# A change to a kernel

A Trainium2 kernel in raw Bass. Each change is traced through the code before it is run; then its result is given, and at the end why.

## The inputs

From the reference program:

~~~python
D_MODEL = 1024
BATCH = 1
SEQ = 512
DEPTH = 1
N_MEM = 256
MIX_WIDTH = D_MODEL
DA_WIDTH = MIX_WIDTH // 2
CV_WIDTH = MIX_WIDTH - DA_WIDTH
DA_HEADS = 4
DA_VDIM = DA_WIDTH // DA_HEADS
DA_QKDIM = DA_VDIM // 2
ROT_DIM = DA_QKDIM // 4
ROPE_THETA = 500000.0
Q_BLOCK = 128
CV_KERNEL = 31
X_HEADS = 4
X_HEAD_DIM = D_MODEL // X_HEADS
D_FF = 2816
FFN_KERNEL = 3
EPS = 1e-6
Q_COLS = DA_HEADS * 2 * DA_QKDIM
K_COLS = DA_HEADS * 2 * DA_QKDIM
V_COLS = DA_HEADS * DA_VDIM
CV_COLS = 2 * CV_WIDTH
IN_COLS = Q_COLS + K_COLS + V_COLS + CV_COLS
SB_HEADS = 8
SB_HEAD_DIM = 128
SB_WIDTH = SB_HEADS * SB_HEAD_DIM
SB_BLOCK = 128
GDN_HEADS = 8
GDN_HEAD_DIM = 128
GDN_WIDTH = GDN_HEADS * GDN_HEAD_DIM
GDN_CONV = 4
GDN_CHUNK = 64
PEER_HEADS = 8
PEER_N_KEYS = 128
PEER_N_EXPERTS = PEER_N_KEYS * PEER_N_KEYS
PEER_D_KEY = 256
PEER_HALF = PEER_D_KEY // 2
PEER_TOPK = 16
PEER_TOKEN_BLOCK = 128
IN_WIDTH = 3 * SB_WIDTH + 3 * GDN_WIDTH + GDN_WIDTH + 2 * GDN_HEADS + 2 * D_MODEL
def setup_inputs(seed=0):
    out = dict(first_inputs(seed))
    for name, value in second_inputs(seed + 1).items():
        if name != "x":
            out[name + "_2"] = value
    return out
def setup_inputs(seed=0):
    import zlib
    import numpy as np
    out = dict(_drawn_inputs(seed))
    spreads = {}
    factors = {'subln_g': 3.09,
     'cv_ln_g': 3.518,
     'cv_ln_b': 3.933,
     'norm_cross_g': 8.0,
     'norm_mem_g': 7.666,
     'norm_ffn_g': 2.794,
     'mix_norm_w_2': 2.962,
     'sb_q_norm_w_2': 25.807,
     'sb_k_norm_w_2': 25.842,
     'gdn_out_norm_w_2': 15.914,
     'ffn_norm_w_2': 26.24}
    for name, (base, spread) in spreads.items():
        noise = np.random.default_rng([zlib.crc32(name.encode()), seed]).standard_normal(out[name].shape)
        drawn = base * np.exp(spread * noise) if base else spread * noise
        out[name] = __import__('jax').numpy.asarray(drawn.astype(out[name].dtype))
    for name, factor in factors.items():
        out[name] = (out[name] * factor).astype(out[name].dtype)
    return out
~~~

## The kernel

This version passes the check below. Parts that the changes do not touch are left out, as marked.

~~~python
import math
from contextlib import ExitStack
import numpy as np
import concourse.bass as bass
from concourse import mybir
P = 128
F32 = mybir.dt.float32
F32R = mybir.dt.float32r
U32 = mybir.dt.uint32
I32 = mybir.dt.int32
ALU = mybir.AluOpType
ACT = mybir.ActivationFunctionType
AX = mybir.AxisListType.X
D = 1024
S = 512
KB = D // P
TB = S // P
NMEM = 256
MB = NMEM // P
EPS = 1e-6
TAPS = 31
FFB = 2816 // P
NH2 = 8
GROUPS = 16
EARLY = 12
BESIDE = (1, 1, 1, 2, 2, 2, 2, 5)
LATE = GROUPS - EARLY
TG = S // 32
NEG = -1e30
CONSTS = {}
# ... lines 31 to 35 left out
N_CONST = _at
PARAMS = {}
# ... lines 38 to 44 left out
N_PARAM = _at
TILE = {}
# ... lines 47 to 50 left out
    TILE[_name] = _at
    _at += _n
N_TILES = _at
RAWS, HIS, LOS = 3, 3, 2
BANK, BEFORE_IN_BANK = [], []
# ... lines 56 to 64 left out
    def put(name, a):
        o, n = CONSTS[name]
        c[:, o:o + n] = a
# ... lines 68 to 94 left out
    def __init__(self, eng, sem):
        self.eng, self.sem, self.n = eng, sem, 0
    def __call__(self, ins):
        ins.then_inc(self.sem, 1)
        self.n = self.n + 1
        self.eng.wait_ge(self.sem, self.n)
class Side:
    def __init__(self, eng, sems, barrier_name, others):
        self.eng, self.sems = eng, sems
        self.n = {}
        self.phase, self.me, self.others = 0, barrier_name, others
    def wait(self, name, k=1):
        self.n[name] = self.n.get(name, 0) + k
        self.eng.wait_ge(self.sems(name), self.n[name])
    def at(self, name, value):
        if value > 0:
            self.eng.wait_ge(self.sems(name), value)
    def made(self, name):
        k = self.n.get("made " + name, 0)
        self.n["made " + name] = k + 1
        return k
    def prime(self, name, k=1):
        self.eng.drain().then_inc(self.sems(name), k)
    def arrive(self):
        self.phase += 1
        self.eng.drain().then_inc(self.sems(self.me), 1)
    def meet(self):
        self.arrive()
        for o in self.others:
            self.eng.wait_ge(self.sems(o), self.phase)
def build(nc, a, first=True, second=True):
    with ExitStack() as ctx:
        sem_of = {}
        def sems(name):
            if name not in sem_of:
                sem_of[name] = ctx.enter_context(nc.semaphore(name))
            return sem_of[name]
        def sb(name, shape, dt=F32, on=None):
            return (on or ctx).enter_context(nc.sbuf_tensor("sb_" + name, shape, dt))
        ps = [ctx.enter_context(nc.psum_tensor(f"bank{i}", [P, 512], F32)) for i in range(8)]
        cst = sb("consts", [P, N_CONST])
        par = sb("params", [P, N_PARAM])
        xT = sb("xT", [P, KB, S])
        hH = sb("hH", [P, KB, S], F32R)
# ... lines 139 to 146 left out
        def C(name, i=0, n=None):
            o, w = CONSTS[name]
            return cst[:, o + i:o + i + (n or w)]
        def PM(name, i=0, n=1):
            return par[:, PARAMS[name][0] + i:PARAMS[name][0] + i + n]
# ... lines 152 to 154 left out
        def over(spec, inner=()):
            with ExitStack() as e:
                got = {n: sb(n, s, d, on=e) for n, s, d in spec}
                for more in inner:
                    got.update(more())
            return got
        B = {}
# ... lines 162 to 191 left out
        W = a["weights"]
        ident, ones = C("ident"), C("ones")
        def tile_ready(E, t):
            E.eng.wait_ge(sems("tile_done"), t + 1)
        def emptied(E, t):
            E.eng.wait_ge(sems(f"bank_free{BANK[t]}"), BEFORE_IN_BANK[t] + 1)
        def empties(ins, t):
            ins.then_inc(sems(f"bank_free{BANK[t]}"), 1)
        def bank(t, w=S):
            return ps[BANK[t]][:, 0:w]
        def square(E, x, w=S, ready="sq_ready"):
            i = E.made("sq")
            E.at("sq_used", i - 3)
            nc.scalar.activation(sq[:, i % 4, 0:w], x, ACT.Square).then_inc(sems(ready), 1)
        def add_square(E, b):
            used = E.n.get("sq_used", 0)
            E.wait("sq_early")
            if b == 1:
                E.at("rb_ready", E.n["made diag"])
                v.tensor_tensor(dg[:, 0, :], sq[:, 0, :], sq[:, 1, :], ALU.add).then_inc(sems("sq_used"), 2)
            elif b:
                E.eng.wait_ge(sems("sq_used"), used + b)
                v.tensor_tensor(dg[:, 0, :], dg[:, 0, :], sq[:, b % 4, :], ALU.add).then_inc(sems("sq_used"), 1)
        def sum_added(E):
            E.at("var_ready", E.n.get("made norm", 0))
            E.n["made sq"] += KB - 1
            E.eng.wait_ge(sems("sq_used"), E.n["made sq"])
            for t in range(TB):
                nc.tensor.matmul(ps[2][:, t:t + 1], dg[:, 0, t * P:(t + 1) * P], ones[:, 0:1], start=(t == 0), stop=True,
                                 skip_group_check=True)
            E.made("norm")
            sum_block(E, False)
        def norm_act(E, groups, nk, src, nt=TB, split=False, squared=False, when=None, **_):
            w = nt * P
            for g in range(0 if squared else groups):
                for k in range(nk):
                    if when:
                        when(k)
                    square(E, src(g, k), w)
            root_act(E, groups * nt)
            if split:
                for g in range(groups):
                    for k in range(nk):
                        hi_part(E, split(g, k)[0], w)
        def root_act(E, m):
            E.wait("var_ready")
            nc.scalar.activation(st[:, 1, 0:m], st[:, 0, 0:m], ACT.Sqrt).then_inc(sems("std_ready"), 1)
        def sum_block(E, first, g=0, nt=TB):
            if first:
                E.at("var_ready", E.made("norm"))
            E.wait("sq_ready")
            i = E.made("sq")
            for t in range(nt):
                o = g * nt + t
                mm = nc.tensor.matmul(ps[2][:, o:o + 1], sq[:, i % 4, t * P:(t + 1) * P], ones[:, 0:1],
                                      start=(first and t == 0), stop=True, skip_group_check=True)
            mm.then_inc(sems("sq_used"), 1)
        def norm_pe(E, groups, nk, src, nt=TB, summed=False, **_):
            w = nt * P
            for g in range(0 if summed else groups):
                for k in range(nk):
                    sum_block(E, g == 0 and k == 0, g, nt)
            for g in range(groups):
                spread_pe(E, w)
        def spread_pe(E, w=S):
            i = E.made("rb")
            E.wait("diag_ready")
            E.at("rb_used", i - 1)
            nc.tensor.matmul(ps[3 + i % 2][:, 0:w], ones, dg[:, i % 2, 0:w],
                             start=True, stop=True).then_inc(sems("rb_ready"), 1)
        def norm_dve(E, chain, groups, nk, src, gain, scale, nt=TB, split=None, dst=None, each="lo_ready"):
            w = nt * P
            root_dve(E, chain, groups, nk, scale, nt)
            diagonal(E, 0, nt)
            held = []
            for g in range(groups):
                if g + 1 < groups:
                    diagonal(E, g + 1, nt)
                spread_out(E, g, nk, src, gain, w, split, dst, each, held)
        def root_dve(E, chain, groups, nk, scale, nt=TB):
            m = groups * nt
            v = nc.vector
            E.wait("sq_used", groups * nk)
            v.tensor_scalar(st[:, 0, 0:m], ps[2][:, 0:m], scale, EPS, ALU.mult, ALU.add).then_inc(sems("var_ready"), 1)
            E.wait("std_ready")
            chain(v.reciprocal(st[:, 2, 0:m], st[:, 1, 0:m]))
            chain(v.tensor_tensor(st[:, 3, 0:m], st[:, 2, 0:m], st[:, 2, 0:m], ALU.mult))
            chain(v.tensor_tensor(st[:, 3, 0:m], st[:, 3, 0:m], st[:, 0, 0:m], ALU.mult))
            chain(v.tensor_scalar(st[:, 3, 0:m], st[:, 3, 0:m], -0.5, 1.5, ALU.mult, ALU.add))
            chain(v.tensor_tensor(st[:, 4, 0:m], st[:, 2, 0:m], st[:, 3, 0:m], ALU.mult))
        def diagonal(E, g, nt=TB):
            i = E.made("diag")
            E.at("rb_ready", i - 1)
            nc.vector.tensor_tensor(dg[:, i % 2, 0:nt * P].rearrange("p (a b) -> p a b", b=P),
                                    ident.unsqueeze(1).to_broadcast([P, nt, P]),
                                    st[:, 4, g * nt:(g + 1) * nt].unsqueeze(2).to_broadcast([P, nt, P]),
                                    ALU.mult).then_inc(sems("diag_ready"), 1)
# ... lines 289 to 313 left out
        def spread_beside(b, at):
            return (2 * (b - at), 2 * (b - at) + 1) if at <= b < at + 4 else ()
        def norm_beside_pe(E, b, k, at=3):
            if k == 6:
                for g in range(4 * b, 4 * b + 4) if b < 2 else ():
                    sum_block(E, g == 0, g)
                for _ in spread_beside(b, at):
                    spread_pe(E)
        def norm_beside_act(E, b, src):
            for g in range(4 * b, 4 * b + 4) if b < 2 else ():
                square(E, src(g, 0))
        def norm_beside_dve(E, chain, b, groups, nk, src, gain, scale, dst, at=3):
            if b == 2:
                root_dve(E, chain, groups, nk, scale)
                diagonal(E, 0)
            for g in spread_beside(b, at):
                if g + 1 < groups:
                    diagonal(E, g + 1)
                spread_out(E, g, nk, src, gain, S, None, dst, None, None)
        def hi_part(E, H, w=S):
            E.wait("v_ready")
            i = E.made("v")
            nc.scalar.activation(H, tmp[:, i % 4, 0:w], ACT.Copy).then_inc(sems("hi_ready"), 1)
        def lo_part(E, what, w=S, name="lo_ready"):
            i, (H, L) = what
            E.wait("hi_ready")
            nc.vector.tensor_tensor(L, tmp[:, i % 4, 0:w], H.bitcast(F32), ALU.subtract).then_inc(sems(name), 1)
        HS = lambda g, k: (hH[:, k, :], hL[:, k, :])
        X = lambda g, k: xT[:, k, :]
        def main_norm(name):
            return dict(groups=1, nk=KB, src=X, gain=lambda g, k: PM(name, k), scale=1.0 / D, split=HS, each="h_ready")
        def beside(name, gain, scale):
            at = lambda g, k: B[name][:, g, :]
            return dict(groups=8, nk=1, src=at, dst=at, gain=gain, scale=scale)
        NORMS = {
# ... lines 349 to 369 left out
        def sb_in(first, kb):
            at = P * 2 if kb == TB - 1 else 0
            return ps[first + min(kb, 2)][:, at:at + qw[kb]]
# ... lines 373 to 376 left out
        G = [{}, {}]
# ... lines 378 to 382 left out
        LEVELS = 7
        X_BANK, Y_BANK = (6, 4), (7, 5)
        col = lambda x: slice(x * P, (x + 1) * P)
        def second_pe(E, products, products_and_sums, parts_ready, one_tile, turn, h_hi, h_lo):
            pe = E.eng
            norm_pe(E, **NORMS["mix2"])
            E.arrive()
            products("sb_qkv", 8, h_hi, h_lo, ready=parts_ready)
            def tiles_beside_norm(name, at=0, after=None, spread=3):
                for b in range(8):
                    one_tile(TILE[name] + at + b, h_hi, h_lo, ready=lambda k: norm_beside_pe(E, b, k, spread))
                    if after and b:
                        after(b - 1)
                if after:
                    after(7)
            def turn_values(b):
                emptied(E, TILE["sb_qkv"] + 16 + b)
                E.at("sbv_turned", b - 1)
                for t in range(TB):
                    mm = turn(ps[5 + b % 2][:, t * P:(t + 1) * P], B["sbv"][:, b, t * P:(t + 1) * P])
                mm.then_inc(sems("sbv_turn"), 1)
# ... lines 404 to 407 left out
            def sb_scores(h, kb):
                E.at("sb_L", 3 * h - min(kb, 2))
                E.at("sb_ls", 3 * h - min(kb, 2))
                mm = nc.tensor.matmul(sb_in(4, kb), B["sbk"][:, h, kb * P:(kb + 1) * P],
                                      B["sbq"][:, h, kb * P:S], start=True, stop=True)
                if kb < TB - 1:
                    mm.then_inc(sems("sb_z"), 1)
            def sb_sums(h, kb):
                E.at("sb_L", 3 * h + 3 - min(kb, 2))
                E.at("sb_la", 3 * h - min(kb, 2))
                mm = nc.tensor.matmul(sb_in(0, kb), C("low"), B["Lp"][:, offs[kb]:offs[kb] + qw[kb]],
                                      start=True, stop=True)
                for later in range(kb + 1, TB):
                    mm = nc.tensor.matmul(sb_in(0, kb)[:, P * (later - kb):], ones,
                                          B["Lp"][:, offs[later]:offs[later] + qw[later]],
                                          start=False, stop=True, skip_group_check=True)
                if kb < TB - 1:
                    mm.then_inc(sems("sb_S"), 1)
# ... lines 426 to 446 left out
            products("branch_sb", 8, lambda k: B["oH"][:, k, :], lambda k: B["oL"][:, k, :],
                     ready=lambda k: E.eng.wait_ge(sems("sb_o_parts"), k + 1))
            E.arrive()
            products("ba", 1, h_hi, h_lo)
# ... lines 451 to 532 left out
            products("branch_gdn", 8, lambda k: B["goH"][:, k, :], lambda k: B["goL"][:, k, :],
                     ready=lambda k: E.eng.wait_ge(sems("gz_done"), k + 1))
            E.arrive()
            products_and_sums("out2", ready=lambda k: E.wait("merged_parts"))
            norm_pe(E, summed=True, **NORMS["ffn2"])
            E.arrive()
# ... lines 539 to 542 left out
            def key_scores(u):
                tb, h = u // 8, u % 8
                E.at("tk_read", 2 * (u - 1))
                for c in range(2):
                    mm = pe.matmul(ps[2 + u % 2][:, c * P:(c + 1) * P], B["qp"][:, 2 * h + c, tb * P:(tb + 1) * P],
                                   B["keys"][:, 2 * h + c, :], start=True, stop=True)
                mm.then_inc(sems("tk_scores"), 1)
            def turn_slots(tb):
                E.at("slots_copied", 3 * tb)
                for c in range(3):
                    E.wait("tk_expert")
                    turn(ps[4 + c][:, 0:P], B["eg"][:, c]).then_inc(sems("slots_turned"), 1)
            n = 0
            key_scores(0)
# ... lines 557 to 579 left out
            def v_tile(t, z, group):
                one_tile(t, lambda k: B["pzH"][:, z, k, :], lambda k: B["pzL"][:, z, k, :],
                         ready=None if group is None else lambda k: E.at("pz_ready", 8 * group + k + 1))
# ... lines 583 to 593 left out
            E.meet()
        def second_act(E, eng, copy_tiles, squares_behind):
            if not first:
                eng.wait_ge(sems("x_in"), 16)
            def normed(k):
                if first and k < KB - 1:
                    E.wait("x_normed")
                elif first:
                    E.at("rb_used", 1 + 1 + 4 + 1 + 1 + 1 + 1)
            norm_act(E, when=normed, **NORMS["mix2"])
            E.meet()
            eng.dma_start(acts[0:8].rearrange("k p s -> p k s"), xT[:]).then_inc(sems("x_kept"), 16)
            copy_tiles("sb_qkv", 8, lambda b: B["sbq"][:, b, :])
            for at, name, norm in ((8, "sbk", "sb_q"), (16, "sbv", "sb_k")):
# ... lines 608 to 686 left out
            for b in range(8):
# ... lines 688 to 691 left out
                for g in spread_beside(b, 3):
                    E.eng.wait_ge(sems("gz"), g + 1)
                    act.activation(B["goH"][:, g, :], B["gq"][:, g, :], ACT.Copy).then_inc(sems("hi_ready"), 1)
            eng.dma_start(xT[:], acts[0:8].rearrange("k p s -> p k s")).then_inc(sems("x_back"), 16)
            for b in range(8):
                E.wait("merged")
                act.activation(hH[:, b, :], B["merged"][:, b, :], ACT.Copy).then_inc(sems("hi_ready"), 1)
            E.meet()
            squares_behind("out2")
# ... lines 701 to 706 left out
            def early_gelu(n):
                t, slot = t0 + n, n % 4
                tile_ready(E, t)
                E.at(f"spilled{slot}", 16 * (n // 4))
                act.activation(sq[:, slot, :], bank(t), ACT.Gelu).then_inc(sems(f"bank_free{BANK[t]}"), 1)
                emptied(E, t)
                eng.dma_start(acts[n], sq[:, slot, :]).then_inc(sems(f"spilled{slot}"), 16)
            def keep_slots(tb):
                for c in range(3):
                    E.wait("slots_turned")
                    act.activation(B["slots"][:, c, tb * P:(tb + 1) * P], ps[4 + c][:, 0:P], ACT.Copy).then_inc(sems("slots_copied"), 1)
# ... lines 718 to 767 left out
            def load_half(i, f):
                E.eng.wait_ge(sems("pz_v"), 8 * (LATE + i - 1) + 4 * f + 4)
                eng.dma_start(B["Gt"][:, :, 4 * f:4 * f + 4, :].rearrange("p g e t -> p g (e t)"), gh[i, f]).then_inc(sems(f"half_in{f}"), 16)
                eng.dma_start(B["Ga"][:, 4 * f:4 * f + 4, :], ah[i, f]).then_inc(sems(f"half_in{f}"), 16)
# ... lines 772 to 780 left out
        def second_dve(E, eng, chain, add_tiles):
            chain(v.tensor_scalar(sc[:, 5:6], PM("sbq"), P ** -0.5, None, ALU.mult))
            if not first:
                eng.wait_ge(sems("x_in"), 16)
            norm_dve(E, chain, **NORMS["mix2"])
            E.meet()
# ... lines 787 to 796 left out
            def output_lo(h):
                E.wait("sb_o_hi")
                v.tensor_tensor(B["oL"][:, h, :], ps[3][:, :], B["oH"][:, h, :].bitcast(F32), ALU.subtract).then_inc(sems("sb_o_parts"), 1)
            for h in range(NH2 + 1):
                if h < NH2:
                    E.wait("sb_t")
                    for m, o, i in parts:
                        z, t_z = ps[4 + m][:, i], sb_t[h % 2][:, o]
                        E.at("sb_S", 3 * h)
                        chain(v.scalar_tensor_tensor(out=B["Lp"][:, o], in0=z, scalar=0.0, in1=t_z, op0=ALU.max, op1=ALU.add))
                        v.scalar_tensor_tensor(out=t_z, in0=z, scalar=0.0, in1=t_z, op0=ALU.min, op1=ALU.subtract).then_inc(sems("sb_ls"), 1)
                        if m == 2:
                            d = slice(offs[3], offs[3] + P)
# ... lines 810 to 871 left out
            for tb in range(TB):
                ts = slice(tb * P, (tb + 1) * P)
                gs = lambda m, c: B["ga"][:, m, tb, 4 * c:4 * c + 4].unsqueeze(2).to_broadcast(bc)
                def next_level(c, lv):
                    g = G[c]
                    v.tensor_tensor(g["N"], g["LT"], wide(C("levels", lv * P, P)), ALU.mult).then_inc(sems("gd_N"), 1)
                for c in range(2):
# ... lines 879 to 884 left out
                    chain(v.tensor_tensor(g["X"], bank4(4), gs(2, c), ALU.subtract))
                    v.tensor_scalar(g["X"], g["X"], 0.0, None, ALU.min).then_inc(sems("gd_dT"), 1)
                    E.wait("gd_turned")
                    v.tensor_tensor(g["kw"], bank4(0), gs(6, c), ALU.mult).then_inc(sems("gd_kw"), 1)
# ... lines 889 to 930 left out
            def gated_lo(g):
                E.wait("hi_ready")
                v.tensor_tensor(B["goL"][:, g, :], B["gq"][:, g, :], B["goH"][:, g, :].bitcast(F32), ALU.subtract).then_inc(sems("gz_done"), 1)
            for b in range(8):
                norm_beside_dve(E, chain, b, at=2, **NORMS["gdn"])
                for g in spread_beside(b, 2):
# ... lines 937 to 940 left out
                    emptied(E, TILE["z"] + g)
                    v.tensor_tensor(B["gq"][:, g, :], B["gq"][:, g, :], xT[:, g, :], ALU.mult).then_inc(sems("gz"), 1)
            gated_lo(6)
            gated_lo(7)
            def merged_lo(b):
                E.wait("hi_ready")
                v.tensor_tensor(hL[:, b, :], B["merged"][:, b, :], hH[:, b, :].bitcast(F32), ALU.subtract).then_inc(sems("merged_parts"), 1)
            for b in range(8):
                t = TILE["branch_gdn"] + b
# ... lines 950 to 1023 left out
            for g in range(LATE):
                E.eng.wait_ge(sems("gates_in"), 16 * g + 16)
                for e in range(9):
                    n = 8 * g + e
                    if e < 8:
                        emptied(E, t0 + e)
                        E.at("pz_ready", n - 3 if e >= 4 else 8 * g)
                        v.tensor_tensor(by_tg(tmp[:, e % 4, :]), by_tg(sq[:, e % 2, :]), B["Gt"][:, :, e, :],
# ... lines 1032 to 1036 left out
                for d in range(8):
                    t = t0 + 8 + d
                    tile_ready(E, t)
                    empties(v.tensor_tensor(xT[:, d, :], xT[:, d, :], bank(t), ALU.add), t)
                t0 += 16
            def early_group(i, z):
                for e in range(9):
                    if i is not None and e < 8:
                        t = t0 + 8 * i + e
                        tile_ready(E, t)
                        empties(v.tensor_tensor(xT[:, e, :], xT[:, e, :], bank(t), ALU.add), t)
                    if z is None:
                        continue
                    m = 8 * (LATE + z) + e
                    if e < 8:
                        E.eng.wait_ge(sems(f"half_in{e // 4}"), 32 * (z + 1))
                        E.at("pz_ready", m - 3)
                        if e == 0:
                            tile_ready(E, t0 + 8 * (z - 2) + 7)
                        v.tensor_tensor(by_tg(tmp[:, e % 4, :]), by_tg(B["Ga"][:, e, :]), B["Gt"][:, :, e, :],
                                        ALU.mult).then_inc(sems("pz_v"), 1)
                    if e >= 1:
                        E.eng.wait_ge(sems("pz_hi"), m)
                        v.tensor_tensor(B["pzL"][:, (z + 1) % 2, e - 1, :], tmp[:, (e - 1) % 4, :],
                                        B["pzH"][:, (z + 1) % 2, e - 1, :].bitcast(F32), ALU.subtract).then_inc(sems("pz_ready"), 1)
            for z in range(EARLY + 1):
                early_group(z - 1 if z else None, z if z < EARLY else None)
            E.meet()
        ENGINES = ("pe", "act", "dve")
        def side(eng, me):
            return Side(eng, sems, f"{me}_idle", [f"{o}_idle" for o in ENGINES if o != me])
        @block.sync
        def _(sp):
            sp.dma_start(cst[:], a["consts"]).then_inc(sems("consts_in"), 16)
            sp.dma_start(par[:], a["params"]).then_inc(sems("consts_in"), 16)
            if first:
                sp.dma_start(B["memT"][:], a["memT"].rearrange("(k p) t -> p k t", p=P)).then_inc(sems("mem_in"), 16)
            sp.dma_start(xT[:], a["xT"].rearrange("(k p) t -> p k t", p=P)).then_inc(sems("x_in"), 16)
            for t in range(N_TILES):
                if t >= RAWS:
                    sp.wait_ge(sems("weights_lo"), t - RAWS + 1)
                sp.dma_start(raw[:, t % RAWS, :], W[t]).then_inc(sems(f"raw_in{t % RAWS}"), 16)
        @block.gpsimd
        def _(pool):
            for t in range(N_TILES):
                pool.wait_ge(sems(f"raw_in{t % RAWS}"), 16 * (t // RAWS) + 16)
                if t >= HIS:
                    pool.wait_ge(sems("tile_done"), t - HIS + 1)
                nc.gpsimd.tensor_scalar(wH[:, t % HIS, :], raw[:, t % RAWS, :], 1.0, 0.0, ALU.mult, ALU.add).then_inc(
                    sems("weights_hi"), 1)
                pool.wait_ge(sems("weights_hi"), t + 1)
                if t >= LOS:
                    pool.wait_ge(sems("tile_done"), t - LOS + 1)
                nc.gpsimd.tensor_tensor(wL[:, t % LOS, :], raw[:, t % RAWS, :], wH[:, t % HIS, :].bitcast(F32),
                                        ALU.subtract).then_inc(sems("weights_lo"), 1)
        @block.tensor
        def _(pe):
            E = side(pe, "pe")
            def three(out, t, H, L, k, start, stop):
                c = slice(P * k, P * k + P)
                hi, lo = wH[:, t % HIS, c], wL[:, t % LOS, c]
                pe.matmul(out, hi, H, start=start, stop=False)
                pe.matmul(out, hi, L, start=False, stop=False)
                return pe.matmul(out, lo, H, start=False, stop=stop)
            def one_tile(t, H, L, w=S, ready=None):
                pe.wait_ge(sems("weights_lo"), t + 1)
                if BEFORE_IN_BANK[t]:
                    pe.wait_ge(sems(f"bank_free{BANK[t]}"), BEFORE_IN_BANK[t])
                for k in range(8):
                    if ready:
                        ready(k)
                    mm = three(bank(t, w), t, H(k), L(k), k, k == 0, k == 7)
                mm.then_inc(sems("tile_done"), 1)
            def parts_ready(k):
                if k < KB - 1:
                    E.wait("h_ready")
                else:
                    E.at("rb_used", E.n["made rb"])
            def products(name, n, H, L, w=S, at=0, ready=None):
                t0 = TILE[name] + at
                for b in range(n):
                    one_tile(t0 + b, H, L, w, ready=None if b else ready)
            def products_and_sums(name, ready=None):
                products(name, KB, h_hi, h_lo, ready=ready)
                sum_added(E)
            def turn(out, in_):
                return nc.tensor.transpose(out, in_, ident)
            h_hi = lambda k: hH[:, k, :]
            h_lo = lambda k: hL[:, k, :]
            pe.wait_ge(sems("consts_in"), 32)
            if first:
                norm_pe(E, **NORMS["mem"])
                m_hi, m_lo = (lambda k: B["mH"][:, k, :]), (lambda k: B["mL"][:, k, :])
                products("ckv", 8, m_hi, m_lo, NMEM, ready=parts_ready)
                for b in range(8):
                    t = TILE["ckv"] + 8 + b
                    one_tile(t, m_hi, m_lo, NMEM)
                    sum_block(E, b == 0)
                    emptied(E, t)
                    E.at("mem_turned", b - 1)
                    for m in range(MB):
                        mm = turn(ps[5 + b % 2][:, m * P:(m + 1) * P], B["vmT"][:, b % 4, m * P:(m + 1) * P])
                    mm.then_inc(sems("mem_turn"), 1)
                norm_pe(E, summed=True, **NORMS["mix"])
                E.arrive()
                products("in_u", 8, h_hi, h_lo, ready=parts_ready)
                products("in_qkv", 8, h_hi, h_lo)
                def exchange(b):
                    emptied(E, TILE["in_qkv"] + b)
                    E.at("roped", b - 1)
                    nc.tensor.matmul(ps[3 + b % 2][:, :], C("swap"), B["qkT"][:, b, :], start=True,
                                     stop=True).then_inc(sems("swapped"), 1)
                for b in range(4):
                    one_tile(TILE["in_qkv"] + 8 + b, h_hi, h_lo,
                             ready=lambda k: exchange(2 * b + k // 5) if k in (4, 7) else None)
                for b in range(4):
                    emptied(E, TILE["in_qkv"] + 8 + b)
                    E.at("v_copied", b - 1)
                    for t in range(TB):
                        mm = turn(ps[5 + b % 2][:, t * P:(t + 1) * P], B["vT"][:, b, t * P:(t + 1) * P])
                    mm.then_inc(sems("v_turned"), 1)
                E.meet()
                units = [(h, i) for h in range(4) for i in range(TB)]
                def scores(u):
                    h, i = units[u]
                    E.at("probs", 2 * (u - 2))
                    for c in range(2):
                        r = slice(64 * c, 64 * c + 64)
                        nc.tensor.matmul(ps[2 * (u % 3) + c][:, 0:P * (i + 1)],
                                                  B["qkT"][r, h, i * P:(i + 1) * P],
                                                  B["qkT"][r, 4 + h, 0:P * (i + 1)], start=True, stop=True).then_inc(sems("scores"), 1)
                scores(0)
                scores(1)
                for u in range(len(units) + 1):
                    if u + 2 < len(units):
                        scores(u + 2)
                    if u < len(units):
                        E.wait("att")
                        E.at("attT", u)
                        for kb in range(units[u][1] + 1):
                            mm = turn(ps[6][:, kb * P:(kb + 1) * P], B["att"][:, u % 2, kb * P:(kb + 1) * P])
                        mm.then_inc(sems("att_turned"), 1)
                    if u >= 1:
# ... lines 1180 to 1195 left out
                def mixed(k):
                    if k < 4:
                        E.at("rb_used", spread - 3 + k)
                    else:
                        E.wait("conv_parts")
# ... lines 1201 to 1204 left out
                for u in range(17):
# ... lines 1206 to 1215 left out
                    if u >= 1:
# ... lines 1217 to 1219 left out
                        E.at("attT", 16 + w - 1)
                        for m in range(MB):
                            mm = turn(ps[4 + w % 2][:, m * P:(m + 1) * P], B["px"][:, w % 2, m * P:(m + 1) * P])
                        mm.then_inc(sems("att_turned"), 1)
                        if i == TB - 1:
                            E.at("attT", 16 + w + 1)
                            E.at("xo_taken", 2 * h)
                            for b in range(2):
                                for m in range(MB):
                                    mm = nc.tensor.matmul(ps[6 + b][:, :], B["vmem"][:, m, (2 * h + b) * P:(2 * h + b + 1) * P],
                                                          B["pxT"][:, h % 2, m, :], start=(m == 0), stop=(m == MB - 1))
                                mm.then_inc(sems("xo"), 1)
                E.meet()
                products_and_sums("co")
                norm_pe(E, summed=True, **NORMS["ffn"])
                E.arrive()
                products("up", 44, h_hi, h_lo, ready=parts_ready)
                E.arrive()
                t0 = TILE["down"]
                for t in range(t0, t0 + 22):
                    pe.wait_ge(sems("weights_lo"), t + 1)
                    for k in range(8):
                        d, f = divmod(8 * (t - t0) + k, FFB)
                        if d == 0:
                            E.eng.wait_ge(sems("z_parts"), f + 1)
                        if f == 0 and d >= 2:
                            E.at("down_taken", d - 1)
                        mm = three(ps[3 + d % 2][:, :], t, B["zH"][:, f, :], B["zL"][:, f, :], k, f == 0, f == FFB - 1)
                        if k == 7:
                            mm.then_inc(sems("tile_done"), 1)
                        elif f == FFB - 1:
                            mm.then_inc(sems("down"), 1)
                sum_added(E)
                norm_pe(E, summed=True, **NORMS["final"])
            if second:
                second_pe(E, products, products_and_sums, parts_ready, one_tile, turn, h_hi, h_lo)
            else:
                E.meet()
        @block.scalar
        def _(eng):
            E = side(eng, "act")
            eng.wait_ge(sems("consts_in"), 32)
            def copy_tiles(name, n, to, w=S, at=0, func=ACT.Copy):
                for b in range(n):
                    t = TILE[name] + at + b
                    tile_ready(E, t)
                    empties(act.activation(to(b), bank(t, w), func), t)
            def squares_behind(name):
                for b in range(KB):
                    emptied(E, TILE[name] + b)
                    square(E, xT[:, b, :], ready="sq_early" if b < KB - 1 else "sq_ready")
            if first:
                E.wait("lam_sums", 2)
                act.activation(sc[:, 2:4], sc[:, 0:2], ACT.Exp).then_inc(sems("lam_exp"), 1)
                eng.wait_ge(sems("mem_in"), 16)
                norm_act(E, **NORMS["mem"])
                copy_tiles("ckv", 8, lambda b: B["kmem"][:, b, :], NMEM)
                eng.wait_ge(sems("x_in"), 16)
                for b in range(8):
                    square(E, xT[:, b, :])
                    if b >= 4:
                        E.at("mem_turn", b - 3)
                    t = TILE["ckv"] + 8 + b
                    tile_ready(E, t)
                    empties(act.activation(B["vmT"][:, b % 4, :], bank(t, NMEM), ACT.Copy), t)
                norm_act(E, squared=True, **NORMS["mix"])
                E.meet()
                eng.dma_start(B["pos"][:], a["pos"].partition_broadcast(P)).then_inc(sems("pos_in"), 16)
                E.wait("angles")
                act.activation(B["sin"][:], B["att"][:, 0, :], ACT.Sin).then_inc(sems("sines"), 1)
                act.activation(B["cos"][:], B["att"][:, 0, :], ACT.Sin, scale=0.5).then_inc(sems("sines"), 1)
                for b in range(4):
                    t = TILE["in_u"] + 2 * b + 1
                    tile_ready(E, t)
                    empties(act.activation(tmp[:, b, :], bank(t), ACT.Sigmoid), t)
                copy_tiles("in_qkv", 8, lambda b: B["qkT"][:, b, :])
                copy_tiles("in_qkv", 4, lambda b: B["vT"][:, b, :], at=8)
                for b in range(4):
                    E.wait("v_turned")
                    act.activation(B["vtok"][:, :, b * P:(b + 1) * P],
                                            ps[5 + b % 2][:, :].rearrange("p (t d) -> p t d", t=TB), ACT.Copy).then_inc(sems("v_copied"), 1)
                E.meet()
                units = [(h, i) for h in range(4) for i in range(TB)]
                def probabilities(u):
                    w = P * (units[u][1] + 1)
                    E.at("att", u - 1)
                    for c in range(2):
                        E.wait("row_max")
                        act.activation(B["p"][:, u % 2, c, 0:w], ps[2 * (u % 3) + c][:, 0:w], ACT.Exp,
                                                bias=ss[:, u % 2, 2 + c:3 + c], scale=0.125,
                                                accum_out=ss[:, u % 2, 4 + c:5 + c]).then_inc(sems("probs"), 1)
# ... lines 1311 to 1322 left out
                E.meet()
                norm_act(E, **NORMS["heads"])
                E.eng.wait_ge(sems("centred"), 4)
                norm_act(E, **NORMS["ln"])
# ... lines 1327 to 1330 left out
                for k in range(4):
                    E.eng.wait_ge(sems("silu"), k + 1)
                    act.activation(hH[:, 4 + k, :], B["cacc"][:, k, :], ACT.Copy).then_inc(sems("hi_ready"), 1)
                E.meet()
                squares_behind("out")
# ... lines 1336 to 1338 left out
                for u in range(17):
# ... lines 1340 to 1345 left out
                    if u >= 1:
# ... lines 1347 to 1353 left out
                        if i == TB - 1:
                            for b in range(2):
                                E.wait("xo")
                                act.activation(hH[:, 2 * h + b, :], ps[6 + b][:, :], ACT.Copy).then_inc(sems("xo_hi"), 1)
                E.meet()
                squares_behind("co")
                norm_act(E, squared=True, **NORMS["ffn"])
                E.meet()
                for i in range(FFB + 2):
# ... lines 1363 to 1372 left out
                    if i >= 2:
                        hi_part(E, B["zH"][:, i - 2, :])
                E.meet()
                for d in range(8):
                    E.eng.wait_ge(sems("down_taken"), d + 1)
                    square(E, xT[:, d, :], ready="sq_early" if d < KB - 1 else "sq_ready")
                norm_act(E, squared=True, **NORMS["final"])
            if second:
                second_act(E, eng, copy_tiles, squares_behind)
            else:
                E.meet()
            eng.dma_start(a["out"].rearrange("(k p) t -> p k t", p=P), xT[:]).then_inc(sems("out_stored"), 16)
            eng.wait_ge(sems("out_stored"), 16)
        @block.vector
        def _(eng):
            E = side(eng, "dve")
            chain = Chain(eng, sems("dve_step"))
            eng.wait_ge(sems("consts_in"), 32)
            def add_tiles(name, n=8):
                for b in range(n):
                    t = TILE[name] + b
                    tile_ready(E, t)
                    empties(v.tensor_tensor(xT[:, b, :], xT[:, b, :], bank(t), ALU.add), t)
                    if b:
                        add_square(E, b - 1)
            if first:
                for n in range(2):
                    chain(v.tensor_tensor(tmp[:, n, 0:64], PM("lam", 128 * n, 64), PM("lam", 128 * n + 64, 64), ALU.mult))
                    v.tensor_reduce(sc[:, n:n + 1], tmp[:, n, 0:64], AX, ALU.add).then_inc(sems("lam_sums"), 1)
                chain(v.tensor_scalar(sc[:, 4:5], PM("subln"), 1.0 - 0.2, None, ALU.mult))
                E.wait("lam_exp")
                chain(v.tensor_scalar(sc[:, 6:7], sc[:, 3:4], sc[:, 2:3], -0.2, ALU.subtract, ALU.add))
                eng.wait_ge(sems("mem_in"), 16)
                norm_dve(E, chain, **NORMS["mem"])
                for b in range(8):
                    E.wait("mem_turn")
                    v.tensor_copy(B["vmem"][:, :, b * P:(b + 1) * P],
                                           ps[5 + b % 2][:, 0:NMEM].rearrange("p (m d) -> p m d", m=MB)).then_inc(sems("mem_turned"), 1)
                eng.wait_ge(sems("x_in"), 16)
                norm_dve(E, chain, **NORMS["mix"])
                E.meet()
                ang, y = B["att"][:, 0, :], B["att"][:, 1, :]
                eng.wait_ge(sems("pos_in"), 16)
                chain(v.tensor_copy(B["attT"][:, 0, :], B["pos"][:]))
                chain(v.tensor_scalar(ang, B["attT"][:, 0, :], C("invfreq"), None, ALU.mult))
                magic = 1.5 * 2.0 ** 23
                chain(v.tensor_scalar(y, ang, 1.0 / (2 * math.pi), magic, ALU.mult, ALU.add))
                chain(v.tensor_scalar(y, y, -magic, None, ALU.add))
                c1 = 6.28125
                c2 = float(np.float32(np.floor((2 * math.pi - c1) * 2 ** 21) / 2 ** 21))
                for c in (c1, c2, 2 * math.pi - c1 - c2):
                    chain(v.scalar_tensor_tensor(out=ang, in0=y, scalar=-c, in1=ang, op0=ALU.mult, op1=ALU.add))
                v.tensor_scalar(ang, ang, 3.1415925, -3.1415925, ALU.min, ALU.max).then_inc(sems("angles"), 1)
                E.wait("sines", 2)
                chain(v.tensor_tensor(B["cos"][:], B["cos"][:], B["cos"][:], ALU.mult))
                chain(v.tensor_scalar(B["cos"][:], B["cos"][:], -2.0, 1.0, ALU.mult, ALU.add))
                chain(v.memset(B["cpad"][:, :, 0:TAPS - 1], 0.0))
                def gate(b):
                    t = TILE["in_u"] + 2 * b
                    tile_ready(E, t)
                    emptied(E, t + 1)
                    empties(v.tensor_tensor(B["cpad"][:, b, TAPS - 1:TAPS - 1 + S], bank(t), tmp[:, b, :], ALU.mult), t)
                units = [(h, i) for h in range(4) for i in range(TB)]
                banked = [ps[2][:, :], ps[7][:, :]]
                def taps(a, b):
                    for n in range(a, min(b, 4 * TAPS)):
                        k, m = n % HALF // 2, n // HALF * 2 + n % 2
                        w = PM("cv_w", m * TAPS + k)
                        x = B["cpad"][:, m, k:k + S]
                        sum_ = banked[m] if m < 2 else B["cacc"][:, m, :]
                        if k == 0:
                            emptied(E, TILE["in_u"] + 2 * m)
                            ins = v.tensor_scalar(sum_, x, w, PM("cv_b", m), ALU.mult, ALU.add)
                        else:
# ... lines 1447 to 1449 left out
                HALF = 2 * TAPS
                BEFORE, BEHIND = 72, 4 * TAPS - 3 * len(units)
# ... lines 1452 to 1470 left out
                def maxima(u):
                    i = units[u][1]
                    for c in range(2):
                        b = ps[2 * (u % 3) + c]
                        E.wait("scores")
                        chain(v.tensor_tensor(b[:, i * P:(i + 1) * P], b[:, i * P:(i + 1) * P], C("causal"), ALU.add))
                        chain(v.tensor_reduce(ss[:, u % 2, c:c + 1], b[:, 0:P * (i + 1)], AX, ALU.max))
                        v.tensor_scalar(ss[:, u % 2, 2 + c:3 + c], ss[:, u % 2, c:c + 1], -0.125, None, ALU.mult).then_inc(sems("row_max"), 1)
# ... lines 1479 to 1501 left out
                for k in range(4):
                    E.wait("hi_ready")
                    v.tensor_tensor(hL[:, 4 + k, :], B["cacc"][:, k, :], hH[:, 4 + k, :].bitcast(F32), ALU.subtract).then_inc(sems("conv_parts"), 1)
                E.meet()
                add_tiles("out")
# ... lines 1507 to 1556 left out
                for d in range(8):
                    if d % 4 == 3:
                        tile_ready(E, TILE["down"] + (22 * (d + 1)) // 8 - 1)
                    else:
                        E.wait("down")
                    v.tensor_tensor(xT[:, d, :], xT[:, d, :], ps[3 + d % 2][:, :], ALU.add).then_inc(sems("down_taken"), 1)
                    if d:
                        add_square(E, d - 1)
# ... lines 1565 to 1570 left out
def pack(w):
    k, m = w.shape
    return w.reshape(k // P, P, m // P, P).transpose(2, 1, 0, 3).reshape(m // P, P, k)
def columns(v, n):
    return np.asarray(v).reshape(n, P).T
def first_weights(i):
    w_in, ckv, up, down = i["w_in"][0], i["w_ckv"][0], i["w_up"][0], i["w_down"][0]
    u = pack(w_in[:, 1536:])
    ups = pack(up)
    pairs = lambda t, n: np.stack([t[:n], t[n:]], 1).reshape(2 * n, P, D)
    downs = down.reshape(FFB, P, 8, P).transpose(2, 0, 1, 3).reshape(22, 8, P, P).transpose(0, 2, 1, 3).reshape(22, P, D)
    return [pack(ckv), pairs(u, 4), pack(w_in[:, :1536]), pack(i["w_out"][0]), pack(i["w_cq"][0]),
            pack(i["w_co"][0]), pairs(ups, FFB), downs]
def parameters(i):
    one = lambda v, n: columns(v, n)
    taps = lambda w, n: np.asarray(w).reshape(w.shape[0], n, P).transpose(2, 1, 0).reshape(P, -1)
    rows = lambda v: np.broadcast_to(np.asarray(v).reshape(1, -1), (P, np.asarray(v).size))
    got = [one(i["norm_mix_g"], 8), one(i["norm_cross_g"], 8), one(i["norm_mem_g"], 8), one(i["norm_ffn_g"], 8),
           one(i["norm_final_g"], 8), one(i["mix_norm_w_2"], 8), one(i["ffn_norm_w_2"], 8), one(i["subln_g"], 1),
           taps(i["cv_dw_w"][0], 4), one(i["cv_dw_b"], 4), one(i["cv_ln_g"], 4), one(i["cv_ln_b"], 4),
           taps(i["ffn_dw_w"][0], 44), one(i["sb_q_norm_w_2"], 1), one(i["sb_k_norm_w_2"], 1),
           taps(i["gdn_conv_w_2"][0], 24), one(i["gdn_out_norm_w_2"], 1),
           rows(i["lam_q1"]), rows(i["lam_k1"]), rows(i["lam_q2"]), rows(i["lam_k2"]),
           rows(i["gdn_a_log_2"]), rows(i["gdn_dt_bias_2"])]
    return np.concatenate(got, 1)
def second_weights(i):
    w = i["w_in_2"][0]
    ba = np.concatenate([w[:, 7168:7184], np.zeros((D, P - 16), w.dtype)], 1)
    u = i["peer_u_2"][0].reshape(GROUPS, 8, P, KB, P).transpose(0, 1, 4, 3, 2).reshape(GROUPS, 8, P, D)
    d = i["peer_v_2"][0].reshape(GROUPS, 8, P, KB, P).transpose(0, 3, 2, 1, 4).reshape(GROUPS, 8, P, D)
    peer = [u[:EARLY].reshape(-1, P, D), np.concatenate([u, d], 1)[EARLY:].reshape(-1, P, D), d[:EARLY].reshape(-1, P, D)]
    return [pack(w[:, :3072]), pack(w[:, 7184:8208]), pack(i["w_branch_sb_2"][0]), pack(ba), pack(w[:, 3072:6144]),
            pack(w[:, 6144:7168]), pack(w[:, 8208:9232]), pack(i["w_branch_gdn_2"][0]), pack(i["w_out_2"][0]),
            pack(i["peer_w_q_2"][0])] + peer
def laid_out(i):
    keys = np.stack([i["peer_keys1_2"][0], i["peer_keys2_2"][0]], 1)
    return {
        "weights": np.concatenate(first_weights(i) + second_weights(i)),
        "consts": constants(),
        "params": np.ascontiguousarray(parameters(i)),
        "xT": np.ascontiguousarray(i["x"][0].T),
        "memT": np.ascontiguousarray(i["mem"][0].T),
        "pos": np.ascontiguousarray(i["positions"][0]),
        "keys": np.ascontiguousarray(keys.transpose(0, 1, 3, 2).reshape(2 * NH2, P, P)),
    }
def kernel(**inputs):
# ... lines 1617 to 1620 left out
    a = {k: nc.dram_tensor(f"in_{k}", v.shape, mybir.dt.from_np(v.dtype), kind="ExternalInput").ap()
         for k, v in arrays.items()}
    a["out"] = nc.dram_tensor("out_xT", (D, S), F32, kind="ExternalOutput").ap()
    a["gates"] = nc.dram_tensor("gates", (TG, P, P, 32), F32, kind="Internal").ap()
    a["acts"] = nc.dram_tensor("acts", (8 * EARLY, P, S), F32, kind="Internal").ap()
# ... lines 1626 to 1629 left out
~~~

## The check

Each version is built for the chip and then run in the instruction-level simulator with its race detector on. The run must end, and the outputs must be finite and agree with the reference within bounds. A version can fail by a data race, a semaphore race, a deadlock, NaN or inf, wrong values, a read of memory that it has not written, or a refusal by the build. The simulator fills memory that was never written with NaN and refuses most reads of bytes that still belong to an earlier tile.

## Change 1, to the kernel above

~~~diff
--- before.py
+++ after.py
@@ -1067,12 +1067,11 @@
             return Side(eng, sems, f"{me}_idle", [f"{o}_idle" for o in ENGINES if o != me])
         @block.sync
         def _(sp):
-            sp.dma_start(cst[:], a["consts"]).then_inc(sems("consts_in"), 16)
-            sp.dma_start(par[:], a["params"]).then_inc(sems("consts_in"), 16)
             if first:
                 sp.dma_start(B["memT"][:], a["memT"].rearrange("(k p) t -> p k t", p=P)).then_inc(sems("mem_in"), 16)
-            sp.dma_start(xT[:], a["xT"].rearrange("(k p) t -> p k t", p=P)).then_inc(sems("x_in"), 16)
             for t in range(N_TILES):
+                if t == RAWS:
+                    sp.dma_start(xT[:], a["xT"].rearrange("(k p) t -> p k t", p=P)).then_inc(sems("x_in"), 16)
                 if t >= RAWS:
                     sp.wait_ge(sems("weights_lo"), t - RAWS + 1)
                 sp.dma_start(raw[:, t % RAWS, :], W[t]).then_inc(sems(f"raw_in{t % RAWS}"), 16)
@@ -1127,17 +1126,20 @@
             if first:
                 norm_pe(E, **NORMS["mem"])
                 m_hi, m_lo = (lambda k: B["mH"][:, k, :]), (lambda k: B["mL"][:, k, :])
-                products("ckv", 8, m_hi, m_lo, NMEM, ready=parts_ready)
-                for b in range(8):
-                    t = TILE["ckv"] + 8 + b
-                    one_tile(t, m_hi, m_lo, NMEM)
-                    sum_block(E, b == 0)
-                    emptied(E, t)
-                    E.at("mem_turned", b - 1)
-                    for m in range(MB):
-                        mm = turn(ps[5 + b % 2][:, m * P:(m + 1) * P], B["vmT"][:, b % 4, m * P:(m + 1) * P])
-                    mm.then_inc(sems("mem_turn"), 1)
-                norm_pe(E, summed=True, **NORMS["mix"])
+                for b in range(19):
+                    if b < 16:
+                        one_tile(TILE["ckv"] + b, m_hi, m_lo, NMEM, ready=None if b else parts_ready)
+                    if 2 <= b < 10:
+                        sum_block(E, b == 2)
+                    if b == 10:
+                        norm_pe(E, summed=True, **NORMS["mix"])
+                    if b >= 11:
+                        w = b - 11
+                        emptied(E, TILE["ckv"] + 8 + w)
+                        E.at("mem_turned", w - 1)
+                        for m in range(MB):
+                            mm = turn(ps[5 + w % 2][:, m * P:(m + 1) * P], B["vmT"][:, w % 4, m * P:(m + 1) * P])
+                        mm.then_inc(sems("mem_turn"), 1)
                 E.arrive()
                 products("in_u", 8, h_hi, h_lo, ready=parts_ready)
                 products("in_qkv", 8, h_hi, h_lo)
@@ -1258,6 +1260,8 @@
         @block.scalar
         def _(eng):
             E = side(eng, "act")
+            eng.dma_start(cst[:], a["consts"]).then_inc(sems("consts_in"), 16)
+            eng.dma_start(par[:], a["params"]).then_inc(sems("consts_in"), 16)
             eng.wait_ge(sems("consts_in"), 32)
             def copy_tiles(name, n, to, w=S, at=0, func=ACT.Copy):
                 for b in range(n):
@@ -1273,16 +1277,23 @@
                 act.activation(sc[:, 2:4], sc[:, 0:2], ACT.Exp).then_inc(sems("lam_exp"), 1)
                 eng.wait_ge(sems("mem_in"), 16)
                 norm_act(E, **NORMS["mem"])
-                copy_tiles("ckv", 8, lambda b: B["kmem"][:, b, :], NMEM)
-                eng.wait_ge(sems("x_in"), 16)
                 for b in range(8):
-                    square(E, xT[:, b, :])
+                    copy_tiles("ckv", 1, lambda _: B["kmem"][:, b, :], NMEM, at=b)
+                    if b == 1:
+                        eng.wait_ge(sems("x_in"), 16)
+                    for k in (0, 1) if b == 1 else (b,) if b > 1 else ():
+                        square(E, xT[:, k, :])
+                for b in range(8):
                     if b >= 4:
                         E.at("mem_turn", b - 3)
                     t = TILE["ckv"] + 8 + b
                     tile_ready(E, t)
                     empties(act.activation(B["vmT"][:, b % 4, :], bank(t, NMEM), ACT.Copy), t)
-                norm_act(E, squared=True, **NORMS["mix"])
+                    if b == 2:
+                        root_act(E, TB)
+                    for k in (2 * b - 6, 2 * b - 5) if b >= 3 else ():
+                        if k < 8:
+                            hi_part(E, hH[:, k, :])
                 E.meet()
                 eng.dma_start(B["pos"][:], a["pos"].partition_broadcast(P)).then_inc(sems("pos_in"), 16)
                 E.wait("angles")
@@ -1404,12 +1415,14 @@
                 chain(v.tensor_scalar(sc[:, 6:7], sc[:, 3:4], sc[:, 2:3], -0.2, ALU.subtract, ALU.add))
                 eng.wait_ge(sems("mem_in"), 16)
                 norm_dve(E, chain, **NORMS["mem"])
-                for b in range(8):
+                def turn_values(b):
                     E.wait("mem_turn")
                     v.tensor_copy(B["vmem"][:, :, b * P:(b + 1) * P],
                                            ps[5 + b % 2][:, 0:NMEM].rearrange("p (m d) -> p m d", m=MB)).then_inc(sems("mem_turned"), 1)
                 eng.wait_ge(sems("x_in"), 16)
                 norm_dve(E, chain, **NORMS["mix"])
+                for b in range(8):
+                    turn_values(b)
                 E.meet()
                 ang, y = B["att"][:, 0, :], B["att"][:, 1, :]
                 eng.wait_ge(sems("pos_in"), 16)
~~~

### Trace

1. The diff, in order.
- Sync queue: the `cst` and `par` loads leave it. The `xT` load moves into the weight loop at `t == RAWS` (3), still incrementing `x_in` by 16.
- Tensor queue: the two ckv loops become `for b in range(19)`. It holds 16 tiles, eight `sum_block` calls at b = 2..9 (`ps[2]`, `sq`), the mix spread at b = 10 (`ps[4]`), and eight turns at b = 11..18 (`ps[5]`, `ps[6]`, `vmT`, `mem_turn`, `mem_turned`).
- Scalar queue, start: it now issues the two constant DMAs on `consts_in`.
- Scalar queue, mem part: `kmem` copies are interleaved with squares of `xT`. The `vmT` copies are interleaved with `root_act` after b = 2 and `hi_part` pairs from b = 3.
- Vector queue: the eight `vmem` copies become `turn_values(b)`, called after `norm_dve(... NORMS["mix"])` instead of before it.

2. Constants. Can a reader use `cst` or `par` early? Each DMA adds 16, and PE, ACT and DVE all wait for `consts_in` at 32, the full sum of both. The Trainium skill's DMA page says only the full increment means the data has landed, and 32 is reachable only with both complete. GpSimd reads only `raw` and `wH`. This closes at `eng.wait_ge(sems("consts_in"), 32)`.

3. The `xT` load. It is issued after weight tiles 0, 1, 2 and before the wait for `weights_lo` >= 1, so nothing blocks it. ACT waits for `x_in` >= 16 before square 0 and DVE waits for 16 before the mix norm. The single DMA on that semaphore gives exactly 16. Closed.

4. Squares against sums. The mem norm takes squares i = 0..7, and mix takes i = 8..15. `square` waits for `sq_used` >= i - 3.
- ACT b = 1: copies tile 1, then squares i = 8 (needs 5) and i = 9 (needs 6). The mem sums give 8.
- PE b = 2: tile 2, then `sum_block(E, True)`, whose `E.at("var_ready", E.made("norm"))` asks for 1, given by the mem norm. Square i = 8 follows ACT's copy of tile 1, which PE has already made.
- ACT b = 5: square i = 13 needs 10, so two mix sums, issued by PE through b = 3.
- ACT b = 7: square i = 15 needs 12, so four mix sums, through PE b = 5. ACT has copied tiles 0..7 by then.
- PE b = 9: tile 9, then sum 7, giving `sq_used` = 16.
No cycle appears here. The bank table is left out, but with two or more banks the copies of tiles up to 7 release tile 9.

5. Root and spread. DVE `root_dve` waits for `sq_used` at 16, reads `ps[2]`, increments `var_ready`, then waits for `std_ready`. ACT runs `root_act` after copying tile 10 (loop b = 2). PE issues tile 10 before `norm_pe(E, summed=True, ...)` at b = 10, so ACT can reach `root_act`. DVE then makes the diagonal (i = 1, so `rb_ready` >= 0, no wait), PE spreads into `ps[3 + 1 % 2]` = `ps[4]`, and `rb_ready` rises. This portion proceeds.

6. Is the turning of values tied to the mix norm in a loop? The waits, with numbers:
- ACT, loop index b >= 4: `E.at("mem_turn", b - 3)` comes first in the trip, ahead of the `hi_part` calls. b = 4 needs 1, b = 5 needs 2, b = 6 needs 3, b = 7 needs 4.
- ACT hi parts: `(2 * b - 6, 2 * b - 5)`: b = 3 gives k = 0, 1; b = 4 gives 2, 3; b = 5 gives 4, 5; b = 6 gives 6, 7; b = 7 gives 8, 9, both skipped.
- PE turn w: `E.at("mem_turned", w - 1)`. w = 0 asks -1 and w = 1 asks 0, and `at` skips both. w = 2 asks 1.
- DVE: `mem_turned` is incremented only in `turn_values`, called after `norm_dve` has been issued in full.

7. Trips by hand.
- PE b = 11: tile 11, turn 0 after tile 8 is emptied: `mem_turn` = 1.
- ACT b = 3: tile 11 copied, hi 0 and 1 as DVE provides `v_ready`.
- PE b = 12: tile 12, turn 1: `mem_turn` = 2.
- ACT b = 4: needs 1, met; tile 12 copied; hi 2, 3. ACT b = 5: needs 2, met; tile 13 comes from PE b = 13, which makes the tile before its turn. hi 4, 5.
- PE b = 13: tile 13 issued, then turn 2 waits for `mem_turned` >= 1, which is still 0.
- ACT b = 6: waits for `mem_turn` >= 3, which only turn 2 supplies. Hi parts 6 and 7 are behind this wait.

8. Can DVE leave the mix norm without hi parts 6 and 7? The body of `spread_out` is left out. The printed lines bound it. The mix norm has `split=HS`, whose second member is `hL[:, k, :]`. PE multiplies by `h_lo` for all eight k in `in_u`. Low parts are formed by `lo_part`, which runs on `nc.vector`, does `E.wait("hi_ready")` once per part, and reads `H` as the subtrahend. `held` is a local list of `norm_dve`, with `spread_out` as its last call, so deferred low parts must be flushed before `norm_dve` returns. No printed line between `norm_dve` and `turn_values` forms them. Thus the eighth `hi_ready` of this norm is awaited on DVE before `turn_values(0)`. The Trainium skill's PSUM page describes the VectorE queue as strict FIFO, and a waiting instruction holds those behind it.

9. The cycle: ACT b = 6 waits for `mem_turn` 3; PE turn 2 waits for `mem_turned` 1; DVE's `turn_values(0)` stands behind the low parts for k = 6 and 7; those wait for `hi_ready` from ACT behind its b = 6 wait. Does any other increment break it? `mem_turned` and `mem_turn` have one printed source each, and neither has been primed in a printed line. In the old order DVE copied the values before the mix norm, and ACT's hi parts followed all eight `vmT` copies, so this edge did not exist.

10. Remaining places. The new overlap lets DVE and ACT write `hL` and `hH` while PE still reads `mH` and `mL` for tiles 12 to 15. Where `mH` and `mL` lie is left out, so an alias cannot be excluded, but nothing printed shows one. `ps[4]` (spread) is apart from `ps[5]` and `ps[6]` (turns). `vmT` has slots b % 4, and copy b waits for turn b - 4 through `mem_turn` >= b - 3, so reuse is ordered.

11. Weighing. The cycle of step 9 depends on counts rather than on timing, so every schedule meets it. It stops in the first layer's setup, before any output. A race from an unseen alias is only possible and would lie slightly earlier. The forecast is a hang, with PE at turn 2, ACT at its seventh `vmT` copy and DVE inside the mix norm.

Verdict before the run: it deadlocks (chance of passing: 4 in 100).

### Result

The version deadlocked.

~~~text
DeadlockException: Deadlock detected!
simulate(): machine quiescent with 20 timeline(s) still parked — deadlock:
  core 0 I-1139: parked on SemWait { wait: SyncWait { sync_type: semaphore, id: 107, ant_name: Some("tile_done"), wait_mode: sem_ge_imm, wait_value: Some(15), wait_reg: None }, receive_overhead_ns: 35 }
  core 0 I-20521: parked on SemWait { wait: SyncWait { sync_type: semaphore, id: 118, ant_name: Some("mem_turn"), wait_mode: sem_ge_imm, wait_value: Some(3), wait_reg: None }, receive_overhead_ns: 4 }
  core 0 I-23331: parked on SemWait { wait: SyncWait { sync_type: semaphore, id: 191, ant_name: Some("hi_ready"), wait_mode: sem_ge_imm, wait_value: Some(15), wait_reg: None }, receive_overhead_ns: 7 }
[cut]
~~~

## Trying a fix

Steps 6 to 9 found this cycle: `mem_turn` 3 is ACT's wait at b = 6, and `hi_ready` 15 is DVE's wait for k = 6, after eight mem parts. `tile_done` 15 is GpSimd's `wL` wait for tile 16. The message is cut. Hi parts must precede b = 6.

~~~diff
--- before.py
+++ after.py
@@ -1292,5 +1292,5 @@
                     if b == 2:
                         root_act(E, TB)
-                    for k in (2 * b - 6, 2 * b - 5) if b >= 3 else ():
+                    for k in (2 * b - 4, 2 * b - 3) if b >= 2 else ():
                         if k < 8:
                             hi_part(E, hH[:, k, :])
~~~

The pairs now run at b = 2 to 5, so hi 6 and 7 need only `mem_turn` 2. DVE then reaches `turn_values(0)`, and turn 2 follows. At b = 2 the pair follows `root_act`, and the spread needs no later ACT copy. All eight parts are still made once, in order. The risk is a hidden fault, such as a ckv tile's bank coinciding with `ps[4]`, or a left-out alias; the printed counts favour a pass. Chance of passing: 84 in 100.

The patched version passed the check.

The run confirms that the cycle is gone; the patched version was not run on a chip. The patch cures the fault and keeps the change's interleaving. It gives up some slack: ACT's `vmT` copies of tiles 11 to 14 now stand behind two more hi parts each. "Hi parts must precede b = 6" holds for DVE's order as it stands. Calling `turn_values(0)` inside the mix norm, after its diagonal and ahead of the low part for k = 6, would also break this cycle; ahead of the diagonal it would wait for turn 0, which PE issues only after the spread.

## Why change 1 failed

The rule comes from the code: a wait must not stand ahead of work that its own increment depends on. In the kernel before the change, DVE copied the values ahead of the mix norm, and ACT's hi parts followed all eight `vmT` copies. A chip would hang too: the counts are the program's own, and the Trainium skill's PSUM page calls the ScalarE and VectorE queues strict FIFO.

The trace in hindsight. The forecast was right. Steps 6 to 9 decided it, and they hold.

Step 8 rested on the left-out body of `spread_out`. The message settles that doubt, since DVE is parked inside the mix norm's low parts. Step 4's closing remark on banks rested on the left-out bank table; PE's finishing tile 13 shows that tile 9 was not blocked.

Step 10's doubt about `mH` and `mL` sharing bytes with `hH` or `hL` rested on left-out allocations. The patched version keeps that overlap, and the race detector raised nothing there.

To carry over. When work that supplies an increment is moved behind other work on one engine, list for each trip which increments are still queued behind each wait. Here every `hi_part` that DVE needs before `turn_values(0)` must precede ACT's wait for the third `mem_turn`.
